# A change to a kernel

A Trainium2 kernel in Tile. Each change is traced through the code before it is run; then its result is given, and at the end why.

## The inputs

From the reference program:

~~~python
D_MODEL = 1024
BATCH = 1
SEQ = 512
DEPTH = 1
GRID_W = 64
CTX_LEN = 256
HEAD_DIM = 64
N_Q_HEADS = 8
N_KV_HEADS = 2
Q_PER_KV = N_Q_HEADS // N_KV_HEADS
ATTN_WIDTH = N_Q_HEADS * HEAD_DIM
KV_WIDTH = N_KV_HEADS * HEAD_DIM
WINDOW = 128
BLOCK = 128
ROPE_BASE = 10000.0
ROPE_PAIRS = HEAD_DIM // 4
CONV_WIDTH = D_MODEL // 2
CONV_K = 3
PEER_HEADS = 8
PEER_KEY_DIM = 256
PEER_N_KEYS = 128
PEER_N_EXPERTS = PEER_N_KEYS * PEER_N_KEYS
PEER_TOPK = 16
PEER_CHUNK = 128
N_MOD = 6
EPS = 1e-6
NEG_INF = -1e30
PROJ_SIZES = (ATTN_WIDTH, KV_WIDTH, KV_WIDTH, CONV_WIDTH, CONV_WIDTH, CONV_WIDTH, D_MODEL, D_MODEL)
PROJ_WIDTH = sum(PROJ_SIZES)
PROJ_SPLITS = tuple(int(s) for s in np.cumsum(PROJ_SIZES)[:-1])
KV_START = ATTN_WIDTH
KV_END = ATTN_WIDTH + 2 * KV_WIDTH
DEPTH_2 = 2
CHUNK = 64
N_MIXERS = 2
MLSTM_HEADS = 4
MLSTM_DK = 128
MLSTM_DV = 256
CONV_W = 4
POOL_WINDOWS = (2, 4, 8, 16)
POOL_GROUPS = 4
POOL_GW = D_MODEL // POOL_GROUPS
MEM_LEN = 256
XATTN_HEADS = 4
def setup_inputs(seed=0):
    out = dict(first_inputs(seed))
    for name, value in second_inputs(seed + 1).items():
        if name != "x":
            out[name + "_2"] = value
    return out
def setup_inputs(seed=0):
    import zlib
    import numpy as np
    out = dict(_drawn_inputs(seed))
    spreads = {}
    factors = {'attn_sink': 8.0,
     'final_g': 2.722,
     'mlstm_norm_g_2': 137.648,
     'pool_scale_2': 62.54,
     'mlp_b1_2': 8.0,
     'mlp_b2_2': 6.344}
    for name, (base, spread) in spreads.items():
        noise = np.random.default_rng([zlib.crc32(name.encode()), seed]).standard_normal(out[name].shape)
        drawn = base * np.exp(spread * noise) if base else spread * noise
        out[name] = jnp.asarray(drawn.astype(out[name].dtype))
    for name, factor in factors.items():
        out[name] = (out[name] * factor).astype(out[name].dtype)
    return out
~~~

## The kernel

This version passes the check below. Parts that the changes do not touch are left out, as marked.

~~~python
import math
from contextlib import ExitStack
import numpy as np
import concourse.bass as bass
import concourse.tile as tile
from concourse import mybir
from concourse.masks import make_identity
F32 = mybir.dt.float32
F32R = mybir.dt.float32r
BF16 = mybir.dt.bfloat16
F16 = mybir.dt.float16
I32 = mybir.dt.int32
# ... lines 13 to 17 left out
P = 128
T = 512
NT = 4
D = 1024
KT = 8
NEG = -1.0e30
EPS = 1e-6
LN_EPS = 1e-5
ALPHA = 4.0 ** 0.25
class Net:
# ... lines 28 to 42 stand in the diff
        self.nc.scalar.copy(h, src)
        self.nc.vector.tensor_sub(l, src, h.bitcast(F32))
    def wload(self, src, pool=None):
        n, wp = src.shape[-1], pool or self.wp
        raw = self.rawp.tile([P, 2048], F32, tag="raw", name="raw")
        self.nc.sync.dma_start(raw[:, :n], src)
        parts = []
        for j in range(0, n, 1024):
            wh = wp.tile([P, 1024], F32R, tag="wh", name="wh")
            wl = wp.tile([P, 1024], F32R, tag="wl", name="wl")
            m = min(1024, n - j)
            self.split(wh[:, :m], wl[:, :m], raw[:, j : j + m])
            parts.append((wh, wl))
        return parts
    def mm3(self, ps, a, b, start, stop):
        mm = self.nc.tensor.matmul
        mm(ps, a[0], b[0], start=start, stop=False)
        mm(ps, a[0], b[1], start=False, stop=False)
        mm(ps, a[1], b[0], start=False, stop=stop)
    def fm(self, ps, halves, ft, X, cols=slice(0, T), nk=8, width=256):
        kk = 1024 // width
        for k in range(nk):
            wh, wl = halves[k // kk]
            s = slice((k % kk) * width + ft * P, (k % kk) * width + (ft + 1) * P)
            self.mm3(ps, (wh[:, s], wl[:, s]), (X[0][:, k, cols], X[1][:, k, cols]), k == 0, k == nk - 1)
    def tm(self, ps, halves, X, t, nk=8, k0=0, width=256, start=True, stop=True):
        kk = 1024 // width
        ts_ = slice(t * P, (t + 1) * P)
        for k in range(nk):
            wh, wl = halves[k // kk]
            s = slice((k % kk) * width, (k % kk + 1) * width)
            self.mm3(
                ps, (X[0][:, k0 + k, ts_], X[1][:, k0 + k, ts_]), (wh[:, s], wl[:, s]),
                start and k == 0, stop and k == nk - 1,
            )
    def to_T(self, x, X, t, npart=P):
        nc = self.nc
        for b in range(2):
            ps = self.pst.tile([P, 512], F32, tag="t", name="psT")
            for j in range(4):
                k = 4 * b + j
                nc.tensor.transpose(ps[:, j * P : (j + 1) * P], x[:, k * P : (k + 1) * P], self.ident)
# ... lines 85 to 90 stand in the diff
        nc.vector.tensor_scalar(a, v, scale, eps, op0=ALU.mult, op1=ALU.add)
        nc.vector.tensor_scalar_mul(b, a, -0.5)
        nc.vector.tensor_scalar(y.bitcast(I32), a.bitcast(I32), 1, None, op0=ALU.logical_shift_right)
        nc.vector.tensor_scalar(
            y.bitcast(I32), y.bitcast(I32), -1, 0x5F3759DF, op0=ALU.mult, op1=ALU.add
        )
        for _ in range(3):
            if n == 1:
                nc.vector.scalar_tensor_tensor(w, y, y, b, op0=ALU.mult, op1=ALU.mult)
# ... lines 100 to 102 left out
            nc.vector.scalar_tensor_tensor(y, w, 1.5, y, op0=ALU.add, op1=ALU.mult)
# ... lines 104 to 112 left out
    def dump_T(self, name, X, nk=KT, n=T):
        if name in self.dbg:
            with self.pool("dbgp", side="right") as dp:
                for k in range(nk):
                    s = dp.tile([P, n], F32, tag="d", name="d")
                    self.nc.vector.tensor_add(s, X[0][:, k, :].bitcast(F32), X[1][:, k, :].bitcast(F32))
                    self.nc.sync.dma_start(self.dbg[name][k * P : (k + 1) * P, :], s)
    def tm_stage(self, X, wsrc, evac, side, nwp=2):
        with self.pool("wx", side=side, bufs=8 - 2 * nwp) as wx:
            w = [self.wload(wsrc[c], wx if c >= nwp else None) for c in range(4)]
            for t in range(NT):
                for half in range(2):
# ... lines 125 to 130 stand in the diff
            tc, nc = self.tc, self.nc
            self.cp = es.enter_context(self.pool("const"))
            self.sm = es.enter_context(self.pool("small", bufs=3))
            self.rawp = es.enter_context(self.pool("raw", bufs=2))
            self.wp = es.enter_context(self.pool("w", bufs=6))
            self.dramp = es.enter_context(tc.tile_pool(name="dram", bufs=1, space=bass.MemoryType.DRAM))
            self.ident = self.cp.tile([P, P], F32, name="ident")
            make_identity(nc, self.ident)
# ... lines 139 to 147 stand in the diff
            self.xattn(0)
            self.mlp(0)
            self.poolmix()
            self.xattn(1)
            self.mlp(1)
            for t in range(NT):
                nc.sync.dma_start(self.out[t * P : (t + 1) * P], self.X[t])
            self.res_es.close()
            self.ps_es.close()
    def gemv(self, raw, j, row, dst, junk):
        self.nc.vector.scalar_tensor_tensor(
            junk, raw[:, j * D : (j + 1) * D], 1.0, row, op0=ALU.mult, op1=ALU.mult, accum_out=dst
        )
    def row(self, dst, cols):
        for b in range(2):
            ps = self.psc.tile([P, 512], F32, tag="c", name="psrow")
            for j in range(4):
                k = 4 * b + j
                self.nc.tensor.transpose(
                    ps[:, j * P : (j + 1) * P], cols[:, k : k + 1].to_broadcast([P, P]), self.ident
                )
            self.nc.scalar.copy(dst[:, b * 512 : (b + 1) * 512], ps)
    def front(self):
        tc, nc, i, cp = self.tc, self.nc, self.i, self.cp
        left = ExitStack()
# ... lines 173 to 180 left out
        rope = cp.tile([P, 2, NT, 32], F32, name="rope")
# ... lines 182 to 196 left out
        self.open_ps()
        actp = left.enter_context(self.pool("act1"))
        H = [actp.tile([P, KT, T], F32R, name=f"h{j}") for j in range(2)]
        HC = None
        attn_es = ExitStack()
        self.attn_in = attn_es.enter_context(self.pool("attn_in", side="right"))
# ... lines 203 to 207 left out
        def split_k(dst, src, cols):
            for kv in range(2):
                own, oth = HALF[kv], HALF[1 - kv]
                nc.scalar.copy(dst[0][own, kv, cols], src[own])
                nc.scalar.copy(dst[0][oth, kv, cols], src[own])
                nc.vector.tensor_sub(dst[1][own, cols], src[own], dst[0][own, kv, cols].bitcast(F32))
        with self.pool("start", side="right") as sp, self.pool("start2", side="right", bufs=2) as sp2, \
                ExitStack() as s3_es:
# ... lines 216 to 236 left out
            for m in range(2):
                xt = sp2.tile([P, D], F32, tag="xt", name="memt", bufs=4)
                nc.sync.dma_start(xt, i["mem"][m])
                self.to_T(xt, MT, m)
            xts, rs = [], []
            wm_es = ExitStack()
            wmp = wm_es.enter_context(self.pool("wm", side="right", bufs=2))
            gv = [self.psa.tile([P, 512], F32, tag="a", name=f"gv{b}") for b in range(2)]
            def mem_kv(c, pool, tag):
                w = self.wload(i["mem_w_kv"][c])
# ... lines 247 to 352 left out
            for t in range(NT):
# ... lines 354 to 359 left out
                for g in range(4):
                    gs = slice(g * P, (g + 1) * P)
                    nc.tensor.transpose(pt[:, gs], qr[:, gs], self.ident)
                ts_ = slice(t * P, (t + 1) * P)
                v = pt.rearrange("p (g t) -> p g t", g=4)
                for kv in range(2):
                    own, oth = HALF[kv], HALF[1 - kv]
                    nc.scalar.copy(Q[own, kv, :, ts_], v[own])
                    nc.vector.tensor_sub(Q[oth, kv, :, ts_], v[own], Q[own, kv, :, ts_].bitcast(F32))
        self.ps_es.close()
        actp2 = left.enter_context(self.pool("act2"))
        Z = [actp2.tile([P, 4, T], F32R, name=f"z{j}") for j in range(2)]
        A = [actp2.tile([P, 4, T], F32R, name=f"at{j}") for j in range(2)]
        with self.pool("att", side="right", bufs=2) as ap, self.psum("ps_s", 2) as ps_s, \
                self.psum("ps_o", 1) as ps_o, self.psum("ps_m", 1) as ps_m:
            def conv_tile(w, c, j):
# ... lines 376 to 378 left out
                for n in range(3):
                    ps[n] = ps_m.tile([P, 512], F32, tag="m", name=f"cv{n}")
                    self.fm(ps[n], w[n], j, H)
                    if n == 0:
                        sb[0] = ap.tile([P, T], F32, tag="cg", name="cg", bufs=1)
                        nc.scalar.copy(sb[0], ps[0])
                    if n == 1:
# ... lines 386 to 392 left out
                        for z in (1, 2):
                            nc.vector.scalar_tensor_tensor(
                                a, m[:, z : z + T], wc[:, z : z + 1], a, op0=ALU.mult, op1=ALU.add
# ... lines 396 to 399 left out
            def conv_units():
                for c in range(2):
                    w = [self.wload(i["w_in"][b + c]) for b in (5, 7, 3)]
# ... lines 403 to 405 left out
            filler = conv_units()
            def scores(n, kv):
                loc = [b for b in (n - 1, n, n + 1) if 0 <= b < NT]
# ... lines 409 to 411 left out
                for g in range(4):
                    ps = ps_s.tile([P, 1024], F32, tag="s", name="ps_s")
                    lo = 512 - P * len(loc)
                    ks = slice(loc[0] * P, (loc[-1] + 1) * P)
                    own = HALF[kv]
                    mm = nc.tensor.matmul
                    mm(ps[:, lo:512], Q[:, kv, g, qs], K[0][:, kv, ks], start=True, stop=False)
# ... lines 419 to 421 left out
                    if n < NT - 1:
                        mm(ps[:, 512 - P : 512], identb, masks[:, 1], start=False, stop=False)
                    mm(ps[:, lo:512], Q[own, kv, g, qs], K[1][own, ks], start=False, stop=True)
# ... lines 425 to 429 left out
                    nc.vector.reduce_max(mx, ps, axis=AX.X)
                    nc.vector.tensor_scalar(nm, mx, -0.125, nsink[:, hd : hd + 1], op0=ALU.mult, op1=ALU.min)
# ... lines 432 to 437 left out
                    ptiles.append(p)
                return ptiles
            def values(n, kv, ptiles):
                loc = [b for b in (n - 1, n, n + 1) if 0 <= b < NT]
# ... lines 442 to 445 left out
                for x, b in enumerate(blocks):
                    pt = ps_m.tile([P, 512], F32, tag="pt", name="pt", bufs=2)
                    for g in range(4):
                        nc.tensor.transpose(
                            pt[:, g * P : (g + 1) * P], ptiles[g][:, x * P : (x + 1) * P], self.ident
# ... lines 451 to 454 left out
                v = po[h0:h1].rearrange("p (g t) -> p g t", g=4)
                self.split(A[0][h0:h1, :, qs], A[1][h0:h1, :, qs], v)
            units = [(n, kv) for n in range(NT) for kv in range(2)]
# ... lines 458 to 473 stand in the diff
                wac = self.wload(i["w_ac"][c])
                for j in range(2):
                    f = 2 * c + j
                    t = []
                    for w, act, half in ((wga, A, 0), (wgv, Z, 1)):
                        pg = self.psa.tile([P, 512], F32, tag="a", name="pg")
                        self.fm(pg, w, j, H)
                        sg = mp.tile([P, T], F32, tag=f"sg{half}", name="sg")
                        nc.scalar.activation(sg, pg, AF.Sigmoid)
                        py = self.other(half).tile([P, 512], F32, tag="tc"[half], name="py")
                        self.fm(py, wac[half : half + 1], j, act, nk=4)
                        nc.vector.tensor_mul(sg, py, sg)
                        t.append(sg)
                    nc.vector.tensor_add(t[0], t[0], t[1])
                    self.split(M[0][:, f], M[1][:, f], t[0])
                for pc in range(8 + 4 * c, 12 + 4 * c):
                    raw = self.rawp.tile([P, 2048], F32, tag="raw", name="raw")
                    nc.sync.dma_start(raw, i["w_mod2"][pc - 8])
                    for j in range(2):
                        f = 2 * pc + j
                        junk = mp.tile([P, D], BF16, tag="junk", name="junk", bufs=1)
                        self.gemv(raw, j, crow, mod[:, f - 16 : f - 15], junk)
        self.dump_T("merged", M)
        left.close()
        self.res_es = ExitStack()
        res = self.res_es.enter_context(self.pool("res"))
        X1 = self.X = [res.tile([P, D], F32, name=f"x_{t}") for t in range(NT)]
# ... lines 501 to 507 stand in the diff
            nc.vector.scalar_tensor_tensor(acol, mod[:, 16:24], 1.0, n2c, op0=ALU.add, op1=ALU.mult)
            self.row(g1, mod[:, 0:8])
            self.row(b2, mod[:, 8:16])
# ... lines 511 to 513 left out
            for t in range(NT):
                nc.sync.dma_start(X1[t], i["x"][t])
            def evac(t, half, ps):
                cs = slice(half * 512, half * 512 + 512)
                tmp = mp.tile([P, D], F32, tag="y", name="mixy")
                nc.vector.tensor_mul(tmp[:, :512], ps, g1[:, cs])
                nc.vector.tensor_add(X1[t][:, cs], X1[t][:, cs], tmp[:, :512])
                if half == 1:
                    y = mp.tile([P, D], F32, tag="y", name="xn")
# ... lines 523 to 529 stand in the diff
            for t in range(NT):
                self.nc.sync.dma_start(self.dbg["x1"][t * P : (t + 1) * P], X1[t])
        self.dump_T("h2", H2)
    def peer(self):
# ... lines 534 to 536 left out
        H2, X = self.H2, self.X
        ua = ExitStack()
        uact = ua.enter_context(self.pool("uact", side="right", bufs=2))
        right = ExitStack()
        rp = right.enter_context(self.pool("route", side="right"))
        scp = right.enter_context(self.pool("scp", side="right", bufs=2))
        VAL = rp.tile([P, NT, 16, 16], F32, name="val")
        IDX = rp.tile([P, NT, 16, 16], U32, name="idx")
        GT = rp.tile([P, 4, T], F16, name="gt")
        iota_n = rp.tile([P, P, 8], F16, name="iota_n")
        iota16 = rp.tile([P, 16], F32, name="iota16")
# ... lines 548 to 552 left out
        def top(hp):
            for t in range(NT):
# ... lines 555 to 557 left out
        with self.pool("qk", side="right", bufs=2) as qp, self.pool("keys", side="right") as kp:
            keys = []
            for b in range(2):
                raw = self.rawp.tile([P, 2048], F32, tag="raw", name="raw")
                if b == 0:
                    nc.sync.dma_start(raw, i["keys"])
                    kraw = raw
                kh = kp.tile([P, 1024], F32R, name=f"kh{b}")
                kl = kp.tile([P, 1024], F32R, name=f"kl{b}")
# ... lines 567 to 572 stand in the diff
                ks = slice((hp % 8) * P, (hp % 8 + 1) * P)
                self.mm3(pss, (kh[:, ks], kl[:, ks]), q, True, True)
                sf = qp.tile([P, T], F32, tag="sf", name="sf")
                nc.scalar.copy(sf, pss)
                pss = self.pst.tile([P, 512], F32, tag="t", name="psst")
                for t in range(NT):
                    ts_ = slice(t * P, (t + 1) * P)
                    nc.tensor.transpose(pss[:, ts_], sf[:, ts_], self.ident)
                sc = scp.tile([P, T], F32, tag="sc", name="sc", bufs=LAG + 2)
                nc.scalar.copy(sc, pss)
                scs.append(sc)
# ... lines 584 to 586 left out
            for hp in range(16):
                c, j = hp // 2, hp % 2
                if c >= 2 and j == 0:
                    w = self.wload(i["w_pq"][c])
                if c < 2:
                    pq = first[hp]
                else:
                    pq = self.psa.tile([P, 512], F32, tag="a", name="pq")
                    self.fm(pq, w, j, H2)
# ... lines 596 to 601 left out
        up = ExitStack()
        u1 = up.enter_context(self.pool("u1", side="right"))
        u2 = up.enter_context(self.pool("u2", side="right", bufs=2))
        route = self.routing(VAL, IDX, GT, iota_n, iota16, u1, u2, gd)
        for c in range(64):
            w = self.wload(i["peer_u"][c])
            a = uact.tile([P, 1024], F32, tag="act", name="act")
            for j in range(2):
                ps = self.psa.tile([P, 512], F32, tag="a", name="psu")
                self.fm(ps, w, j, H2)
# ... lines 612 to 615 left out
            else:
                next(route, None)
                if c % 5 != 4:
                    next(route, None)
        for _ in route:
            pass
        up.close()
        right.close()
        self.hh_es.close()
        self.ps_es.close()
        self.va_es = ua
        self.xt_es = ExitStack()
        with self.psum("ps_v", 1) as ps_v, self.pool("v1", side="right", bufs=2) as v2:
            po = [[ps_v.tile([P, 512], F32, name=f"po{t}{h}") for h in range(2)] for t in range(NT)]
# ... lines 630 to 638 left out
            for b in range(16):
                g = v2.tile([P, 32, P], F32, tag="g", name="g")
                nc.sync.dma_start(g, gd[:, :, b * P : (b + 1) * P].rearrange("c p f -> p c f"))
                for c in range(4 * b, 4 * b + 4):
                    a = v2.tile([P, 1024], F32, tag="a", name="va", bufs=4)
                    nc.sync.dma_start(a, actd[c])
                    w = self.wload(i["peer_v"][:, c * 2048 : (c + 1) * 2048])
                    for j in range(2):
                        m = v2.tile([P, T], F32, tag="m", name="m")
                        n = 2 * (c - 4 * b) + j
                        nc.vector.tensor_mul(
                            m.rearrange("p (c t) -> p c t", c=32),
                            a[:, j * T : (j + 1) * T].rearrange("p (c t) -> p c t", c=32),
                            g[:, :, n * 16 : (n + 1) * 16],
# ... lines 653 to 659 stand in the diff
                            late.append((ga, w[j]))
            fg = v2.tile([P, D], F32, tag="a", name="fg", bufs=4)
            nc.sync.dma_start(fg, i["final_g"].partition_broadcast(P))
            for t in range(NT):
                for x, (ga, w) in enumerate(late):
                    part(t, ga, w, False, x == len(late) - 1)
                for h in range(2):
# ... lines 667 to 669 left out
                    nc.vector.tensor_add(X[t][:, cs], X[t][:, cs], y)
                self.dump("x2", X[t], lambda d: d[t * P : (t + 1) * P])
                junk = v2.tile([P, D], F32, tag="a", name="junk", bufs=4)
                r = self.rms(X[t], junk)
                nc.vector.scalar_tensor_tensor(X[t], X[t], r, fg, op0=ALU.mult, op1=ALU.mult)
                self.dump("b1", X[t], lambda d: d[t * P : (t + 1) * P])
        lnp = self.lnp = self.res_es.enter_context(self.pool("lnrows"))
        self.xsums = [None] * NT
        self.lng = lnp.tile([P, D], F32, name="lng")
        self.lnb = lnp.tile([P, D], F32, name="lnb")
        ua.close()
        xtp = self.xt_es.enter_context(self.pool("xt"))
# ... lines 682 to 688 stand in the diff
        dv.max_index(x[:, 0:8], v[:, 0:8], s)
        dv.match_replace(s2, v[:, 0:8], s, -3.0e38)
        dv.max(v[:, 8:16], s2)
        dv.max_index(x[:, 8:16], v[:, 8:16], s2)
    def routing(self, VAL, IDX, GT, iota_n, iota16, u1, u2, gd):
        nc = self.nc
        for t in range(NT):
# ... lines 696 to 699 left out
            for hh in range(4):
# ... lines 701 to 703 left out
                nc.vector.tensor_tensor(
                    cand, v[:, :, 0, :, None].to_broadcast([P, 2, 16, 16]),
                    v[:, :, 1, None, :].to_broadcast([P, 2, 16, 16]), op=ALU.add,
# ... lines 707 to 715 left out
            nc.vector.reduce_sum(zs, G, axis=AX.X)
# ... lines 717 to 719 left out
            J = []
            for z in range(2):
# ... lines 722 to 729 left out
                for hf in range(2):
# ... lines 731 to 736 left out
                    nc.vector.tensor_tensor(
                        e4, e4, f[:, 4 * hf : 4 * hf + 4, z, None, :].to_broadcast([P, 4, 16, 16]), op=ALU.mult
                    )
                    nc.vector.reduce_sum(jz[:, 64 * hf : 64 * hf + 64], eq, axis=AX.X)
                J.append(jz)
                yield
            pt = self.pst.tile([P, 512], F32, tag="t", name="pjt")
            for z, s in enumerate((J[0], J[1], G.rearrange("p h k -> p (h k)"))):
                nc.tensor.transpose(pt[:, z * P : (z + 1) * P], s, self.ident)
            ts_ = slice(t * P, (t + 1) * P)
            nc.scalar.copy(GT[:, 0:2, ts_], pt[:, : 2 * P].rearrange("p (z t) -> p z t", z=2))
            r = u1.tile([P, P], F32, tag="r", name="r")
            nc.scalar.activation(r, pt[:, 2 * P : 3 * P], AF.Copy, scale=32768.0)
            nc.scalar.copy(GT[:, 2, ts_], r)
            nc.vector.tensor_sub(GT[:, 3, ts_], r, GT[:, 2, ts_])
            yield
            for c in range(8):
                gs = u2.tile([P, P, 16], F32, tag="gs", name="gs")
                for b in range(2):
# ... lines 756 to 760 left out
                    for z in range(2, 4):
                        nc.vector.tensor_tensor(oh[z], oh[1], bc(z), op=ALU.mult)
                    for q in range(2):
                        pg = self.psc.tile([P, 512], F32, tag="c", name="pg")
# ... lines 765 to 777 left out
    def new_xt(self, side):
        es = ExitStack()
        xp = es.enter_context(self.pool("xt", side=side))
# ... lines 781 to 784 left out
    def residual(self, t, half, y, alpha=ALPHA):
        x = self.X[t][:, half * 512 : half * 512 + 512]
        if half == 0:
            self.xsum = self.sm.tile([P, 2], F32, tag="xsum", name="xsum", bufs=6)
            self.xsums[t] = self.xsum
        self.nc.vector.scalar_tensor_tensor(
            x, x, alpha, y, op0=ALU.mult, op1=ALU.add, accum_out=self.xsums[t][:, half : half + 1]
        )
    def ln(self, t, XT, name=None):
        nc, x, xs = self.nc, self.X[t], self.xsums[t]
        nm = self.sm.tile([P, 1], F32, tag="lnm", name="lnm")
        nc.vector.tensor_scalar(nm, xs[:, 0:1], xs[:, 1:2], -1.0 / D, op0=ALU.add, op1=ALU.mult)
# ... lines 797 to 800 left out
        nc.vector.scalar_tensor_tensor(y, x, nm, self.lng, op0=ALU.add, op1=ALU.mult)
        r = self.rsqrt(ss, 1.0 / D, LN_EPS, "ln")
        nc.vector.scalar_tensor_tensor(x, y, r, self.lnb, op0=ALU.mult, op1=ALU.add)
# ... lines 804 to 810 stand in the diff
            n = 0
            for w in ws:
                for j in range(2):
                    if cols.start == 0:
# ... lines 815 to 820 stand in the diff
        vd = self.dramp.tile([4, P, 1024], F32, name="vd")
        right = ExitStack()
        vp = right.enter_context(self.pool("mv", side="right"))
        sel = vp.tile([4, 4, P], F32R, name="sel")
        ones = vp.tile([P, 2], F32R, name="ones")
        PC = vp.tile([P, 14 * 4], F32, name="pc")
        NA = [vp.tile([4, T], F32R, name=f"na{z}") for z in range(2)]
        cmask = vp.tile([P, NT, P], BF16, name="cmask")
        identb = vp.tile([P, P], BF16, name="identb2")
        qkp = right.enter_context(self.pool("mqk", side="right"))
        QK = [qkp.tile([P, KT, T], F32R, name=f"mqk{j}") for j in range(2)]
        nc.gpsimd.memset(cmask, 0.0)
        nc.gpsimd.affine_select(out=cmask, in_=cmask, compare_op=ALU.is_ge, fill=NEG, base=0,
                                pattern=[[0, NT], [1, P]], channel_multiplier=-1)
# ... lines 835 to 839 left out
        nc.scalar.copy(sel, sel0)
        onef = self.sm.tile([P, 2], F32, tag="onef", name="onef")
        nc.gpsimd.memset(onef, 1.0)
        nc.scalar.copy(ones, onef)
# ... lines 844 to 847 left out
        with self.pool("min", side="left", bufs=2) as mp, ExitStack() as rows_es:
            rw = rows_es.enter_context(self.pool("mrow", side="right"))
            def conv(ps, f):
                m = mp.tile([P, T + 3], F32, tag="m", name="m", bufs=4)
                a = mp.tile([P, T], F32, tag="a", name="a")
                nc.vector.memset(m[:, 0:3], 0.0)
                nc.scalar.copy(m[:, 3:], ps)
                w = cw[:, 4 * f : 4 * f + 4]
                nc.vector.tensor_scalar_mul(a, m[:, 3:], w[:, 3:4])
                for z in range(3):
                    nc.vector.scalar_tensor_tensor(a, m[:, z : z + T], w[:, z : z + 1], a, op0=ALU.mult, op1=ALU.add)
                nc.scalar.activation(a, a, AF.Silu)
                self.split(QK[0][:, f], QK[1][:, f], a)
# ... lines 861 to 872 stand in the diff
                s = slice(k * 64, (k + 1) * 64)
                self.mm3(pg[:64], (wg[0][0][:, s], wg[0][1][:, s]), (XT[0][:, k], XT[1][:, k]), k == 0, k == 7)
            row = lambda nm, n=T: rw.tile([4, n], F32, name=nm)
# ... lines 876 to 884 left out
            for I in range(NT):
                s = slice(I * P, (I + 1) * P)
                nc.vector.tensor_tensor_scan(bl[:, s], one, zf[:, s], 0.0, ALU.mult, ALU.add)
            nc.vector.tensor_sub(zi, zi, bl)
            R = rw.tile([4, 14, P], F32, name="R")
# ... lines 890 to 892 left out
            for I in range(NT):
                s = slice(I * P, (I + 1) * P)
                a0 = I * (I + 1) // 2
                for J in range(I):
                    nc.vector.tensor_scalar_add(R[:, a0 + J], R[:, a0 - I + J], bl[:, I * P - 1 : I * P])
                nc.vector.tensor_copy(R[:, a0 + I], zi[:, s])
                if I:
                    nc.vector.tensor_add(init[:, I : I + 1], A[:, I * P - 1 : I * P], bl[:, I * P - 1 : I * P])
                nc.vector.tensor_tensor_scan(
                    A[:, s], one, zi[:, s], init[:, I : I + 1], ALU.mult, ALU.max
                )
            nc.vector.tensor_scalar_mul(u, A, -1.0)
# ... lines 905 to 915 stand in the diff
                    ps = self.psa.tile([P, 512], F32, tag="a", name="psv")
                    for t in range(2):
                        self.tm(ps[:, t * 256 : (t + 1) * 256], w, XT, 2 * t2 + t)
# ... lines 919 to 924 stand in the diff
        with self.pool("mcore", side="left", bufs=2) as mp:
            og = []
            for h in range(4):
                V = self.wload(vd[h])[0]
                pe = [self.pst.tile([P, 512], F32, tag="t", name=f"pe{z}") for z in range(2)]
# ... lines 930 to 934 left out
                for J in range(NT):
                    n = T - J * P
                    ps = self.psa.tile([P, 512], F32, tag="a", name="psS")
                    ks, qs = slice(J * P, J * P + P), slice(J * P, T)
                    self.mm3(ps[:, :n], (QK[0][:, 4 + h, ks], QK[1][:, 4 + h, ks]),
                             (QK[0][:, h, qs], QK[1][:, h, qs]), True, True)
                    e = mp.tile([P, T], F32, tag="e", name="e")
                    for I in range(J, NT):
                        col = 4 * (I * (I + 1) // 2 + J) + h
                        s = slice(I * P, (I + 1) * P)
                        nc.scalar.activation(e[:, (I - J) * P : (I - J + 1) * P], pe[I == J][:, s], AF.Exp,
                                             bias=PC[:, col : col + 1])
                    nc.vector.scalar_tensor_tensor(e[:, :n], ps[:, :n], 128.0 ** -0.5, e[:, :n],
                                                   op0=ALU.mult, op1=ALU.mult)
                    w = [mp.tile([P, n], F32R, tag=f"w{J}{z}", name=f"w{J}{z}", bufs=1) for z in range(2)]
                    self.split(w[0], w[1], e[:, :n])
                    W.append(w)
                dens, ss = (self.sm.tile([P, 4], F32, tag=nm, name=nm) for nm in ("den", "hss"))
                for I in range(NT):
                    ps = self.psa.tile([P, 512], F32, tag="a", name="psn")
# ... lines 955 to 966 left out
                    em = PC[:, 40 + 4 * I + h : 41 + 4 * I + h]
                    nc.vector.tensor_scalar(den, ps[:, 256:257], -1.0, em, op0=ALU.mult, op1=ALU.max)
# ... lines 969 to 972 left out
                    junk = mp.tile([P, 256], F32, tag="hj", name="hj", bufs=1)
                    nc.scalar.activation(junk, hv, AF.Square, scale=1.0 / 16.0, accum_out=ss[:, I : I + 1])
                r = self.rsqrt(ss, 1.0, LN_EPS, "mh")
                for I in range(NT):
                    hv = HN[I][:, hs]
                    nc.vector.tensor_scalar_mul(hv, hv, r[:, I : I + 1])
                w = self.wload(i["ml_in"][8 + h])
                og.append(self.wp.tile([P, 1024], F32R, tag="wh" if h % 2 else "wl", name="og"))
                for j in range(2):
                    f = 2 * h + j
                    ps = self.psc.tile([P, 512], F32, tag="c", name="pso")
                    self.fm(ps, w, j, XT)
# ... lines 985 to 987 left out
        right.close()
        yp = ExitStack()
        ypp = yp.enter_context(self.pool("my", side="right"))
        Y = [ypp.tile([P, KT, T], F32R, name=f"my{j}") for j in range(2)]
        with self.pool("myt", side="right", bufs=2) as mp:
            for t in range(NT):
                ts_ = slice(t * P, (t + 1) * P)
                for b in range(2):
                    ps = self.psc.tile([P, 512], F32, tag="c", name="psyT")
                    for j in range(4):
                        k = 4 * b + j
                        nc.tensor.transpose(ps[:, j * P : (j + 1) * P], HN[t][:, k * P : (k + 1) * P], self.ident)
                    y = mp.tile([P, 4, P], F32, tag="y", name="y")
                    ks = slice(4 * b, 4 * b + 4)
# ... lines 1002 to 1005 left out
                    self.split(Y[0][:, ks, ts_], Y[1][:, ks, ts_], y)
        hp.close()
        self.xt_es.close()
        self.side = "left"
        self.xt_es, XT = self.new_xt("left")
        self.ln_rows(0, 0)
        def evac(t, half, ps):
            self.residual(t, half, ps)
            if half:
                self.ln(t, XT, "L0a")
        self.tm_stage(Y, i["ml_out"], evac, "right")
        yp.close()
        self.XT = XT
    def xattn(self, l):
        nc, i, XT, side = self.nc, self.i, self.XT, self.side
        other = "right" if side == "left" else "left"
        oe = ExitStack()
        O = [oe.enter_context(self.pool(f"xo{j}", side=other)).tile([P, KT, T], F32R, name=f"xo{j}") for j in range(2)]
        with self.pool("xa", side=other, bufs=2) as xp, self.pool("xa4", side=other, bufs=4) as xp4:
            pq = self.fm_first([self.wload(i["xq"][4 * l + c]) for c in range(2)], XT)
            for h in range(4):
                if h >= 2:
                    w = self.wload(i["xq"][4 * l + h])
                    pq += [self.psa.tile([P, 512], F32, tag="a", name="pxq") for _ in range(2)]
                    for j in range(2):
                        self.fm(pq[2 * h + j], w, j, XT)
# ... lines 1032 to 1034 left out
                kv = self.wload(self.kvd[h])[0]
                for tp in range(2):
                    ps = self.pst.tile([P, 512], F32, tag="t", name="pxs")
# ... lines 1038 to 1045 left out
                    nc.vector.reduce_max(mx, ps.rearrange("p (z m) -> p z m", z=2), axis=AX.X)
# ... lines 1047 to 1052 left out
                    pt = self.psc.tile([P, 512], F32, tag="c", name="pxt")
                    for z in range(2):
                        nc.vector.tensor_scalar_mul(p[:, z], p[:, z], zs[:, z : z + 1])
                        for m in range(2):
                            nc.tensor.transpose(pt[:, m * 256 + z * P : m * 256 + (z + 1) * P],
                                                p[:, z, m * P : (m + 1) * P], self.ident)
                    PT = [xp4.tile([P, 512], F32R, tag=f"pt{z}", name=f"xpt{z}", bufs=2) for z in range(2)]
                    self.split(PT[0], PT[1], pt)
                    po = self.psc.tile([P, 512], F32, tag="c", name="pxo")
# ... lines 1062 to 1069 left out
        self.xt_es.close()
        self.xt_es, XT2 = self.new_xt(side)
        self.ln_rows(l, 1)
        def evac(t, half, ps):
            self.residual(t, half, ps)
            if half:
                self.ln(t, XT2, f"L{l}b")
        self.tm_stage(O, i["xo"][4 * l : 4 * l + 4], evac, other)
        oe.close()
        self.XT = XT2
    def mlp(self, l):
        nc, i, XT, side = self.nc, self.i, self.XT, self.side
        other = "right" if side == "left" else "left"
# ... lines 1083 to 1085 left out
        nxt = l == 1 and None
        X = self.X
        with self.pool("mlpc", side=other) as cp, self.pool("mlp", side=other, bufs=2) as mp:
            b1 = cp.tile([P, 32], F32, name="b1")
            b2 = cp.tile([P, D], F32, name="b2")
            nc.sync.dma_start(b1, i["b1"][l])
            nc.sync.dma_start(b2, i["b2"][l].partition_broadcast(P))
            self.ln_rows(l, 2)
            for t in range(NT):
                nc.vector.scalar_tensor_tensor(X[t], X[t], ALPHA, b2, op0=ALU.mult, op1=ALU.add)
            def layer1(g):
                ws = [self.wload(i["w1"][16 * l + 2 * g + c]) for c in range(2)]
                if g == 0:
                    pss = self.fm_first(ws, XT)
                Hg = [mp.tile([P, 4, T], F32R, tag=f"hg{z}", name=f"hg{z}") for z in range(2)]
                for f in range(4):
                    if g == 0:
                        ps = pss[f]
                    else:
                        ps = self.psa.tile([P, 512], F32, tag="a", name="ps1")
                        self.fm(ps, ws[f // 2], f % 2, XT)
                    r = mp.tile([P, T], F32, tag="r", name="r")
                    r2 = mp.tile([P, T], F32, tag="r2", name="r2")
# ... lines 1109 to 1112 left out
            def layer2(g, Hg):
                ws = []
                for z in range(2):
                    ws += self.wload(i["w2"][8 * l + g][:, 2048 * z : 2048 * z + 2048])
                for t in range(NT):
                    for half in range(2):
                        ps = self.other(half).tile([P, 512], F32, tag="tc"[half], name="ps2")
                        for c in range(2):
                            self.tm(ps[:, c * 256 : (c + 1) * 256], [ws[2 * half + c]], Hg, t, nk=4)
                        cs = slice(half * 512, half * 512 + 512)
                        if g == 7:
                            self.residual(t, half, ps, 1.0)
                        else:
                            nc.vector.tensor_add(X[t][:, cs], X[t][:, cs], ps)
                    if g == 7:
                        self.ln(t, None, f"L{l}c")
            Hg = layer1(0)
            for g in range(8):
                nx = layer1(g + 1) if g < 7 else None
                layer2(g, Hg)
                Hg = nx
        self.xt_es.close()
    def poolmix(self):
        nc, i = self.nc, self.i
        X = self.X
        self.side = "left"
        with self.pool("pm", side="right") as pp, self.pool("pm2", side="right", bufs=2) as p2:
            band = pp.tile([P, 4 * 272], F32R, name="band")
            bf = p2.tile([P, 4 * 272], F32, tag="bf", name="bf")
            nc.sync.dma_start(bf, i["pm_band"])
            nc.scalar.copy(band, bf)
# ... lines 1144 to 1150 left out
            for z in range(2):
# ... lines 1152 to 1155 left out
                    nc.vector.tensor_mul(v, v, scale[:, None, gs].to_broadcast([P, 2, 256]))
                wh = self.wp.tile([P, 1024], F32R, tag="wh", name="wh")
                wl = self.wp.tile([P, 1024], F32R, tag="wl", name="wl")
                self.split(wh, wl, r)
                w.append((wh, wl))
            self.xt_es, XT = self.new_xt("left")
            self.ln_rows(1, 0)
            prev = None
            for t in range(NT):
                xs = [p2.tile([P, D], F32R, tag=f"xs{z}", name=f"xs{z}") for z in range(2)]
                self.split(xs[0], xs[1], X[t])
                Df = [p2.tile([P, KT, P], F32R, tag=f"df{z}", name=f"df{z}") for z in range(2)]
                for b in range(2):
                    ps = self.psc.tile([P, 512], F32, tag="c", name="psd")
                    for j in range(4):
                        k = 4 * b + j
                        g = 272 * (k // 2)
                        m = band[:, g : g + P] if t == 0 else band[:, g + P : g + 2 * P]
                        o = ps[:, j * P : (j + 1) * P]
                        ks = slice(k * P, (k + 1) * P)
                        nc.tensor.matmul(o, xs[0][:, ks], m, start=True, stop=False)
                        nc.tensor.matmul(o, xs[1][:, ks], m, start=False, stop=t == 0)
                        if t:
                            for z in range(2):
                                nc.tensor.matmul(o[:, :16], prev[z][:, ks], band[:, g + 2 * P : g + 272],
                                                 start=False, stop=z == 1)
                    src = ps.rearrange("p (k t) -> p k t", k=4)
                    if t == 0:
                        d = p2.tile([P, 2, 2, P], F32, tag="d", name="d")
                        nc.vector.tensor_mul(d, ps.rearrange("p (g k t) -> p g k t", g=2, k=2),
                                             rc[:, 2 * b : 2 * b + 2, None].to_broadcast([P, 2, 2, P]))
                        src = d.rearrange("p g k t -> p (g k) t")
                    self.split(Df[0][:, 4 * b : 4 * b + 4], Df[1][:, 4 * b : 4 * b + 4], src)
                prev = xs
                for half in range(2):
                    ps = self.psa.tile([P, 512], F32, tag="a", name="psy")
                    for g2 in range(2):
                        g = 2 * half + g2
                        for kk in range(2):
                            s = slice((g2 * 2 + kk) * 256, (g2 * 2 + kk + 1) * 256)
                            self.mm3(ps[:, g2 * 256 : (g2 + 1) * 256], (Df[0][:, 2 * g + kk], Df[1][:, 2 * g + kk]),
                                     (w[half][0][:, s], w[half][1][:, s]), kk == 0, kk == 1)
                    self.residual(t, half, ps)
                self.ln(t, XT, "L1a")
        self.XT = XT
def prep(a):
    a = {k: np.asarray(v) for k, v in a.items()}
    def chunks(w, n=256):
        k, f = w.shape
        return np.ascontiguousarray(
# ... lines 1206 to 1210 left out
    o["x"] = a["x"].reshape(NT, P, D)
# ... lines 1212 to 1242 left out
    o["ml_in"] = chunks(w[:, :3072])
# ... lines 1244 to 1262 left out
    o["b2"] = a["mlp_b2_2"]
# ... lines 1264 to 1266 left out
    band, rc = [], []
    for win in (2, 4, 8, 16):
# ... lines 1269 to 1272 left out
        band.append(np.concatenate([own - eye * cnt, own / win - eye, (tp - s_ < win).astype(np.float32) / win], axis=1))
        rc.append(np.broadcast_to((1.0 / cnt).astype(np.float32), (P, P)))
    o["pm_band"] = np.ascontiguousarray(np.concatenate(band, axis=1), dtype=np.float32)
# ... lines 1276 to 1282 left out
    o["rope"] = np.ascontiguousarray(tab.reshape(2, NT, P, 32).transpose(2, 0, 1, 3))
# ... lines 1284 to 1297 left out
~~~

## The check

Each version is built for the chip and then run in the instruction-level simulator with its race detector on. The run must end, and the outputs must be finite and agree with the reference within bounds. A version can fail by a data race, a semaphore race, a deadlock, NaN or inf, wrong values, a read of memory that it has not written, or a refusal by the build. The simulator fills memory that was never written with NaN and refuses most reads of bytes that still belong to an earlier tile. Tile gives a tile its slot at its first write; tiles of one tag take their slots in the order in which the code first writes them, while other ready work may be reordered; a deadlock over slots is found when the kernel is built.

## Change 1, to the kernel above

~~~diff
--- before.py
+++ after.py
@@ -28,15 +28,15 @@
     def __init__(self, tc, ins, out, dbg=None):
         self.tc, self.nc, self.i, self.out = tc, tc.nc, ins, out
         self.dbg = dbg or {}
+        self.pend = []
     def pool(self, name, side="left", bufs=1):
         return self.tc.tile_pool(name=name, bufs=bufs, side=side, reuse_waits="tile")
     def psum(self, name, bufs):
         return self.tc.tile_pool(name=name, bufs=bufs, space=PSUM, reuse_waits="tile")
-    def open_ps(self):
+    def open_ps(self, order="tac"):
         self.ps_es = ExitStack()
-        self.pst = self.ps_es.enter_context(self.psum("pst", 2))
-        self.psa = self.ps_es.enter_context(self.psum("psa", 4))
-        self.psc = self.ps_es.enter_context(self.psum("psc", 2))
+        for x in order:
+            setattr(self, "ps" + x, self.ps_es.enter_context(self.psum("ps" + x, 4 if x == "a" else 2)))
     def other(self, n):
         return self.psc if n else self.pst
     def split(self, h, l, src):
@@ -85,6 +85,12 @@
             v = ps.rearrange("p (k t) -> p k t", k=4)
             s = slice(t * P, (t + 1) * P)
             self.split(X[0][:, 4 * b : 4 * b + 4, s], X[1][:, 4 * b : 4 * b + 4, s], v)
+    def later(self, *a):
+        self.pend.append(a)
+    def flush(self):
+        for a in self.pend:
+            self.to_T(*a)
+        self.pend = []
     def rsqrt(self, v, scale, eps, name):
         nc, n = self.nc, v.shape[-1]
         a, b, y, w = (self.sm.tile([P, n], F32, tag=f"rs{z}_{n}", name=f"{name}{z}", bufs=6 if z == 2 else 3) for z in range(4))
@@ -125,6 +131,8 @@
                     ps = self.psa.tile([P, 512], F32, tag="a", name=f"tm{t}")
                     for c in range(2):
                         self.tm(ps[:, c * 256 : (c + 1) * 256], w[2 * half + c], X, t)
+                    if half == 1:
+                        self.flush()
                     evac(t, half, ps)
     def build(self, upto="z"):
         with ExitStack() as es:
@@ -139,9 +147,6 @@
             self.kvd = self.dramp.tile([4, P, 1024], F32, name="kvd")
             self.front()
             if upto == "x1":
-                self.hh_es.close()
-                self.res_es.close()
-                self.ps_es.close()
                 return
             self.peer()
             self.mlstm()
@@ -458,16 +463,17 @@
             nxt = scores(*units[0])
             for x, u in enumerate(units):
                 pts, nxt = nxt, scores(*units[x + 1]) if x + 1 < len(units) else None
-                if u[1] == 0:
+                if x in (0, 2, 4):
                     next(filler, None)
                 values(*u, pts)
+            next(filler, None)
         self.dump_T("attn", A, nk=4)
         self.dump_T("cv", Z, nk=4)
         attn_es.close()
         right = ExitStack()
         M = [right.enter_context(self.pool("merged", side="right")).tile([P, KT, T], F32R, name="mg0")]
         M.append(right.enter_context(self.pool("merged2", side="right")).tile([P, KT, T], F32R, name="mg1"))
-        self.open_ps()
+        self.open_ps("atc")
         with self.pool("mtmp", side="right", bufs=2) as mp:
             for c in range(4):
                 wga, wgv = self.wload(i["w_in"][9 + c]), self.wload(i["w_in"][13 + c])
@@ -501,7 +507,9 @@
         self.hh_es = ExitStack()
         xp = self.hh_es.enter_context(self.pool("h2b"))
         H2 = self.H2 = [xp.tile([P, KT, T], F32R, name=f"h2{j}") for j in range(2)]
-        with self.pool("mix", side="right") as rp, self.pool("mix2", side="right", bufs=2) as mp:
+        self.mix_es = ExitStack()
+        mp = self.mix_es.enter_context(self.pool("mix2", bufs=2))
+        with self.pool("mix", side="right") as rp:
             a2, g1 = rp.tile([P, D], F32, name="a2row"), rp.tile([P, D], F32, name="g1row")
             b2 = rp.tile([P, D], F32, name="b2row")
             nc.vector.tensor_add(mod, mod, modb)
@@ -523,7 +531,7 @@
                     r = self.rms(X1[t], y)
                     nc.vector.scalar_tensor_tensor(y, X1[t], r, a2, op0=ALU.mult, op1=ALU.mult)
                     nc.vector.tensor_add(y, y, b2)
-                    self.to_T(y, H2, t)
+                    self.later(y, H2, t)
             self.tm_stage(M, i["w_mix"], evac, "right", nwp=3)
         right.close()
         if "x1" in self.dbg:
@@ -567,6 +575,7 @@
                 self.split(kh, kl, kraw[:, b * 1024 : (b + 1) * 1024])
                 keys.append((kh, kl))
             first = self.fm_first([self.wload(i["w_pq"][c]) for c in range(2)], H2)
+            self.mix_es.close()
             def score(hp, q):
                 pss = self.psc.tile([P, 512], F32, tag="c", name="pss")
                 kh, kl = keys[hp // 8]
@@ -653,7 +662,7 @@
                         )
                         ga = [v2.tile([P, T], F32R, tag=f"ga{z}", name=f"ga{z}", bufs=6) for z in range(2)]
                         self.split(ga[0], ga[1], m)
-                        if c < 62:
+                        if c < 61:
                             for t in range(NT):
                                 part(t, ga, w[j], c == 0 and j == 0, False)
                         else:
@@ -682,7 +691,9 @@
         XT = self.XT = [xtp.tile([P, KT, T], F32R, name=f"xt{j}") for j in range(2)]
         self.open_ps()
         for t in range(NT):
-            self.to_T(X[t], XT, t)
+            self.later(X[t], XT, t)
+            if t == 1:
+                self.flush()
     def top16(self, v, x, s, s2):
         dv = self.nc.vector
         dv.max(v[:, 0:8], s)
@@ -804,7 +815,7 @@
         if name:
             self.dump(name, x, lambda d: d[t * P : (t + 1) * P])
         if XT is not None:
-            self.to_T(x, XT, t)
+            self.later(x, XT, t)
     def fm_first(self, ws, X):
         pss = []
         for cols in (slice(0, 256), slice(256, 512)):
@@ -815,6 +826,7 @@
                         pss.append(self.psa.tile([P, 512], F32, tag="a", name="psf"))
                     self.fm(pss[n][:, cols], w, j, X, cols=cols)
                     n += 1
+            self.flush()
         return pss
     def mlstm(self):
         tc, nc, i, XT = self.tc, self.nc, self.i, self.XT
@@ -861,12 +873,6 @@
             pss = self.fm_first([self.wload(i["ml_in"][c]) for c in range(2)], XT)
             for f in range(4):
                 conv(pss[f], f)
-            for c in range(2, 4):
-                w = self.wload(i["ml_in"][c])
-                for j in range(2):
-                    ps = self.psa.tile([P, 512], F32, tag="a", name="psqk")
-                    self.fm(ps, w, j, XT)
-                    conv(ps, 2 * c + j)
             wg = self.wload(i["ml_gate"])
             pg = self.psc.tile([P, 512], F32, tag="c", name="pgate")
             for k in range(KT):
@@ -905,11 +911,12 @@
             self.split(NA[0], NA[1], u)
             nc.vector.tensor_add(A, A, bl)
             nc.scalar.activation(R[:, 10:14].rearrange("p a b -> p (a b)"), A, AF.Exp, scale=-1.0)
-            pc = self.psc.tile([P, 512], F32, tag="c", name="pcols")
-            for n in range(14):
-                nc.tensor.transpose(pc[:, 4 * n : 4 * n + 4], R[:, n], self.ident[:4, :4])
-            nc.scalar.copy(PC, pc[:, :56])
-            rows_es.close()
+            for c in range(2, 4):
+                w = self.wload(i["ml_in"][c])
+                for j in range(2):
+                    ps = self.psa.tile([P, 512], F32, tag="a", name="psqk")
+                    self.fm(ps, w, j, XT)
+                    conv(ps, 2 * c + j)
             for c in range(4):
                 w = self.wload(i["ml_in"][4 + c])
                 for t2 in range(2):
@@ -919,6 +926,12 @@
                     v = mp.tile([P, T], F32, tag="v", name="v")
                     nc.scalar.copy(v, ps)
                     nc.sync.dma_start(vd[c][:, t2 * T : (t2 + 1) * T], v)
+                if c == 0:
+                    pc = self.psc.tile([P, 512], F32, tag="c", name="pcols")
+                    for n in range(14):
+                        nc.tensor.transpose(pc[:, 4 * n : 4 * n + 4], R[:, n], self.ident[:4, :4])
+                    nc.scalar.copy(PC, pc[:, :56])
+                    rows_es.close()
         hp = ExitStack()
         hn = hp.enter_context(self.pool("mh", side="left"))
         HN = [hn.tile([P, D], F32, name=f"hn{t}") for t in range(NT)]
~~~

### Trace

1. Hunks in order.
   - `Net` gains `self.pend`. `open_ps` takes a pool order (pst 2 banks, psa 4, psc 2).
   - `later`/`flush` queue `to_T` calls and issue them on demand.
   - `tm_stage` flushes before `evac` of half 1.
   - The `upto == "x1"` exit loses three closes.
   - The conv filler runs at x = 0, 2, 4 and once after the loop. Merge uses `open_ps("atc")`.
   - Pool `mix2` moves to the left side and lives until `peer`. The mix `evac` uses `later`, and `peer` closes `mix_es` after `fm_first`.
   - `c < 62` becomes `c < 61`.
   - The end of `peer` queues X[t] and flushes at t == 1.
   - `ln` uses `later`; `fm_first` flushes after each column range.
   - In `mlstm` the q/k chunks 2 and 3 move behind the gate scans, and the `pcols` transposes and `rows_es.close()` move to c == 0.

2. PSUM order. "atc" opens 4 + 2 + 2 = 8 banks, the same sum as "tac". The attention pools before it use ps_s 2 x 2 banks, ps_o 1, ps_m 1 + 2, which is also 8, and their `with` ends first. The names `psa`, `pst` and `psc` are all set by `setattr`. The sum closes at 8 of 8. The early-exit edit is skipped, since `upto` defaults to "z".

3. Filler. Before, `u[1] == 0` held at x = 0, 2, 4, 6, giving four `next` calls. Now there are three plus one after the loop, again four. The last call is indented inside the `with` that owns `ap` and `ps_m`, so the `m` bank and the `cg` tile still exist. Z is written before `fm(py, wac[half : half + 1], j, act, nk=4)` reads it. The yield positions are left out, but the number of resumptions is equal.

4. Mix `evac` under tag `y` with 2 slots. Per t the tiles are tmp (half 0), tmp (half 1) and xn.
   - t = 0: tmp in slot 0, tmp in slot 1, xn0 in slot 0.
   - t = 1: tmp in slot 1. At half 1 the flush transposes xn0 before tmp and xn1 are first written, in code order.
   
   Does any tile wait for a reader issued later? No: the reader of xn0 precedes the tile that needs its slot. A middle trip, t = 2, repeats this code order. After t = 3, xn3 is pending, and `mix_es` stays open until `fm_first` in `peer` has flushed.

5. That `fm_first(…, H2)` reads columns 0:256 (t = 0, 1), flushes, then reads 256:512. H2 columns 384:512 arrive at the flush, before their read. On the left stack `mix2` sits above `h2b` and closes before `hh_es`, so the nesting holds. Several tags of `peer` are left out, so a byte total for the added 8 KiB of tag `y` cannot be formed.

6. `c < 61`: the late set is c = 61, 62, 63 with two j each, so 6 `ga` pairs against `bufs=6`. The weights are 3 loads x 2 parts = 6 `wh`/`wl` against `bufs=6`. `late` is drained before any further load. The first `part` has `c == 0 and j == 0` and the last stops at `x == len(late) - 1`. It fits exactly.

7. End of `peer`: t = 0 and 1 are flushed, giving XT columns 0:256. Columns for t = 2 and 3 wait for `fm_first` in `mlstm`, which flushes before it reads 256:512. The gate matmuls read full XT after that. The moved q/k convs fill QK 4 to 7 before `mcore` reads `QK[0][:, 4 + h, ks]`. R is complete before the moved transposes, and `rows_es` closes after they are issued. PC is copied before `mcore`. Nothing here is read early.

8. `mlstm` output: `tm_stage` flushes t = 0, 1, 2 at half 1 of t = 1, 2, 3, and leaves X[3] queued. `xattn(0)` starts with `fm_first(..., XT)`, which flushes it after columns 0:256. No printed line changes X[3] in between.

9. `xattn(0)` ends with (X[3], XT2, 3) queued. Is X[3] still intact when it is transposed? `mlp` runs `nc.vector.scalar_tensor_tensor(X[t], X[t], ALPHA, b2, op0=ALU.mult, op1=ALU.add)` for all t before `layer1(0)` calls `fm_first`. The flush therefore transposes 1.414 * x + b2 instead of x. The dependency tracking follows code order, so this is ordered and race-free, but the MLP input of rows 384 to 511 is wrong. `flush` is a new name, so no left-out old line can call it. This is a finite-value fault, seen only in the output.

10. `poolmix` next. `self.xt_es, XT = self.new_xt("left")` makes fresh tiles. For each t, `self.ln(t, XT, "L1a")` now only appends to `pend`. `poolmix` calls neither `tm_stage` nor `fm_first`; its matmuls are direct and its `mm3` reads Df. The queue after `mlp(0)` is empty, because `fm_first` cleared it and `self.ln(t, None, ...)` adds nothing. So `poolmix` ends with four entries and no write to XT.

11. `xattn(1)` takes `XT = self.XT` and calls `fm_first`. Its first range, `slice(0, 256)`, issues `fm` with moving operands `X[0][:, k, 0:256]` and `X[1][:, k, 0:256]` for k = 0 to 7, four feature tiles in all. The transposes for t = 0 and 1 come only at the `flush()` after that range. Nothing else printed writes those bytes. The body of `new_xt` is left out in part; its use elsewhere shows tiles filled by `to_T`. The first matmul thus reads tiles with no prior write: NaN bytes, or bytes of whatever tile had the space. Columns 256:512 would be written in time, columns 0:256 never.

12. Could the flush be hoisted above those matmuls by reordering? The transposes' copies write XT after the matmuls read it in code order, a write-after-read dependency, so they stay behind. The read fails on every schedule.

13. Weighing. Steps 2 to 8 show buffer counts and pending reads that hold. Step 9 gives wrong finite values, judged only by comparison at the end. Step 11 is certain on every schedule and stops the run, or the tile tracking, at the read itself, so it is met first. The forecast is a read of never-written memory in `xattn(1)`, with the wrong MLP input behind it. A builder that rejects or stalls on a tile read before its first write is the remaining doubt about the label.

Verdict before the run: it reads memory that it has not written, or goes out of bounds (chance of passing: 2 in 100).

### Result

The version read memory that it had not written, or went out of bounds.

~~~text
RuntimeError: Attempt to read data for sbuf tensor xt0_24354 (id: 3162) accessed memory that's potentially conflicting with
  - xt0_20526 (line 792, 
~~~

## Trying a fix

Step 11: the tensor read is `xt0_24354` (id 3162), likely from `poolmix`; `xt0_20526`, with line 792, where the message is cut, is the earlier claimant. `poolmix` must flush behind its matmuls. Step 9's slip needs `mlp`'s rescale behind `layer1(0)`; flushing earlier would lose the deferral.

~~~diff
--- before.py
+++ after.py
@@ -1105,6 +1105,4 @@
             nc.sync.dma_start(b2, i["b2"][l].partition_broadcast(P))
             self.ln_rows(l, 2)
-            for t in range(NT):
-                nc.vector.scalar_tensor_tensor(X[t], X[t], ALPHA, b2, op0=ALU.mult, op1=ALU.add)
             def layer1(g):
                 ws = [self.wload(i["w1"][16 * l + 2 * g + c]) for c in range(2)]
@@ -1141,4 +1139,6 @@
                         self.ln(t, None, f"L{l}c")
             Hg = layer1(0)
+            for t in range(NT):
+                nc.vector.scalar_tensor_tensor(X[t], X[t], ALPHA, b2, op0=ALU.mult, op1=ALU.add)
             for g in range(8):
                 nx = layer1(g + 1) if g < 7 else None
@@ -1210,4 +1210,5 @@
                                      (w[half][0][:, s], w[half][1][:, s]), kk == 0, kk == 1)
                     self.residual(t, half, ps)
+                self.flush()
                 self.ln(t, XT, "L1a")
         self.XT = XT
~~~

`poolmix` now transposes tiles 0 to 2 at t = 1 to 3, so columns 0:256 are written before `xattn(1)` reads them; its `fm_first` flushes tile 3. In both `mlp` calls X[3] is transposed before it is rescaled, and `layer2` still sees the rescaled X. No buffer is added. The risk is a left-out line of `layer1` that uses X, or a wrong value that the first stop hid; both seem small. Chance of passing: 88 in 100.

The patched version passed the check.

The run confirms that the patched version, not run on a chip, ends and agrees with the reference. It does not prove the moved rescale alone. The patch cures the fault and keeps the deferral. "`poolmix` must flush behind its matmuls" is too strong: any flush after `ln` has queued t = 0 and 1, and before `xattn(1)` reads `slice(0, 256)`, would do. `self.dump_T("h2", H2)` also precedes the last flush, when "h2" is in `dbg`.

## Why change 1 failed

The deciding rules are that a write stays behind a conflicting read that comes before it in the code, as in step 12, and that the simulator refuses most reads of bytes still belonging to an earlier tile, from the check's description. Before the change, `ln` called `to_T` itself, so XT was written before `poolmix` ended.

A chip would be harmed by such a program. By code order the matmuls of the first four feature tiles take old bytes for rows 0 to 255, giving wrong queries.

The trace in hindsight. The forecast was right. Steps 10 and 11 decided it.

In step 11, "columns 0:256 never" holds only when read as never in time: the flush after the first range drains all four entries, so `to_T` for t = 0 and 1 does write them, but after the matmuls that needed them.

The second fault, in step 9, is real in the code, but no run shows it: the first run stopped before its outputs were compared. The patched version lacks it, because the `ALPHA` scaling now follows `layer1(0)`, whose `fm_first` flushes X[3] first. The first result settles the doubt in step 13 about the label.

Step 5 left the space total open over left-out tags. Step 11 leaned on the body of `new_xt`, which is printed only in part.

To carry over. When an immediate write is turned into a queued one, list for every producer the first reader of the tile and the flush before it, including producers that call none of the flushing helpers. Check too that nothing alters the queued source before its flush.
